# A change to a kernel

A Trainium2 kernel in raw Bass. Each change is traced through the code before it is run; then its result is given, and at the end why.

## The inputs

From the reference program:

~~~python
D_MODEL = 1024
BATCH = 1
SEQ = 1024
DEPTH = 2
BLOCK = 128
ROPE_THETA = 500000.0
ROPE_FRACTION = 4
EPS = 1e-6
CONV_CH = 512
CONV_K = 3
DIFF_HEADS = 4
DIFF_DK = 64
DIFF_DV = 128
SWA_Q_HEADS = 16
SWA_KV_HEADS = 4
SWA_HEAD_DIM = 64
SWA_WINDOW = 128
MEM_LEN = 256
XATTN_HEADS = 4
XATTN_HEAD_DIM = 128
N_GROUPS = 4
EXPERTS_PER_GROUP = 8
N_EXPERTS = N_GROUPS * EXPERTS_PER_GROUP
TOP_K = 2
EXPERT_HIDDEN = 512
A_IN = 3 * CONV_CH
DIFF_QK = DIFF_HEADS * 2 * DIFF_DK
B_IN = 2 * DIFF_QK + DIFF_HEADS * DIFF_DV
HYB_IN = A_IN + B_IN
HYB_OUT = CONV_CH + DIFF_HEADS * DIFF_DV
SWA_QW = SWA_Q_HEADS * SWA_HEAD_DIM
SWA_KVW = SWA_KV_HEADS * SWA_HEAD_DIM
SWA_IN = SWA_QW + 2 * SWA_KVW
XATTN_W = XATTN_HEADS * XATTN_HEAD_DIM
kernel_name = "hybrid_conv_diffattn_swa_sink_xmem_hmoe"
_drawn_inputs = setup_inputs
def setup_inputs(seed: int = 0) -> dict:
    key = jax.random.key(seed)
    ks = iter(jax.random.split(key, 32))
    n_even = (DEPTH + 1) // 2
    n_odd = DEPTH // 2
    f32 = jnp.float32
    def nrm(shape, scale):
        return jax.random.normal(next(ks), shape, f32) * scale
    def gain(shape):
        return 1.0 + 0.05 * jax.random.normal(next(ks), shape, f32)
    D = D_MODEL
    return {
        "x": nrm((BATCH, SEQ, D), 1.0),
        "mem": nrm((BATCH, MEM_LEN, D), 1.0),
        "mem_norm": gain((D,)),
        "mem_w_kv": nrm((D, 2 * XATTN_W), D ** -0.5),
        "norm_mix": gain((DEPTH, D)),
        "norm_xattn": gain((DEPTH, D)),
        "norm_ffn": gain((DEPTH, D)),
        "hyb_w_in": nrm((n_even, D, HYB_IN), D ** -0.5),
        "hyb_conv_w": nrm((n_even, CONV_K, CONV_CH), CONV_K ** -0.5),
        "diff_lambda": nrm((n_even, 4, DIFF_DK), 0.1),
        "diff_subln": gain((n_even, DIFF_DV)),
        "hyb_w_out": nrm((n_even, HYB_OUT, D), HYB_OUT ** -0.5),
        "swa_w_qkv": nrm((n_odd, D, SWA_IN), D ** -0.5),
        "swa_b_qkv": nrm((n_odd, SWA_IN), 0.02),
        "swa_sinks": nrm((n_odd, SWA_Q_HEADS), 0.5),
        "swa_w_out": nrm((n_odd, SWA_QW, D), SWA_QW ** -0.5),
        "swa_b_out": nrm((n_odd, D), 0.02),
        "xattn_w_q": nrm((DEPTH, D, XATTN_W), D ** -0.5),
        "xattn_w_o": nrm((DEPTH, XATTN_W, D), XATTN_W ** -0.5),
        "moe_w_group": nrm((DEPTH, D, N_GROUPS), D ** -0.5),
        "moe_b_group": nrm((DEPTH, N_GROUPS), 0.01),
        "moe_w_router": nrm((DEPTH, D, N_EXPERTS), D ** -0.5),
        "moe_b_router": nrm((DEPTH, N_EXPERTS), 0.01),
        "moe_w_gate_up": nrm((DEPTH, N_EXPERTS, D, 2 * EXPERT_HIDDEN), D ** -0.5),
        "moe_w_down": nrm((DEPTH, N_EXPERTS, EXPERT_HIDDEN, D), EXPERT_HIDDEN ** -0.5),
        "final_norm": gain((D,)),
    }
def setup_inputs(seed=0):
    import zlib
    import numpy as np
    out = dict(_drawn_inputs(seed))
    spreads = {}
    factors = {'norm_xattn': 3.13, 'swa_sinks': 5.827, 'moe_b_group': 3.819, 'moe_b_router': 3.401}
    for name, (base, spread) in spreads.items():
        noise = np.random.default_rng([zlib.crc32(name.encode()), seed]).standard_normal(out[name].shape)
        drawn = base * np.exp(spread * noise) if base else spread * noise
        out[name] = __import__('jax').numpy.asarray(drawn.astype(out[name].dtype))
    for name, factor in factors.items():
        out[name] = (out[name] * factor).astype(out[name].dtype)
    return out
~~~

## The kernel

This version passes the check below. Parts that the changes do not touch are left out, as marked.

~~~python
import math
from contextlib import ExitStack
import concourse.bass as bass
from concourse import mybir
P = 128
ALU = mybir.AluOpType
ACT = mybir.ActivationFunctionType
F32 = mybir.dt.float32
BF16 = mybir.dt.bfloat16
U32 = mybir.dt.uint32
I32 = mybir.dt.int32
AX = mybir.AxisListType.X
D = 1024
S = 1024
KD = D // P
NB = S // P
# ... lines 17 to 21 left out
NG, EPG, NE = 4, 8, 32
EH = 512
EPS = 1e-6
NEG = -1.0e30
# ... lines 26 to 45 left out
def build(nc, x, mem, mem_norm, mem_w_kv, norm_mix, norm_xattn, norm_ffn, hyb_w_in, hyb_conv_w,
# ... lines 47 to 50 left out
    with ctx:
        def sb(name, shape, dt=F32):
            return ctx.enter_context(nc.sbuf_tensor(name, shape, dt))
# ... lines 54 to 73 left out
        hT = sb("hT", [P, KD, S])
        yT = sb("yT", [P, KD, S])
        W = sb("W", [P, 14336])
        prob = sb("prob", [P, 2048])
        probT = sb("probT", [P, 1024])
        qk = sb("qk", [P, 3, S])
# ... lines 80 to 87 left out
        iota = sb("iota", [P, P])
# ... lines 89 to 118 left out
        pairs = [ctx.enter_context(nc.psum_tensor(f"pair{i}", [P, 1024], F32)) for i in range(3)]
        A, B, C = (t[:, :] for t in pairs)
        pO = ctx.enter_context(nc.psum_tensor("pO", [P, 512], F32))
        pU = ctx.enter_context(nc.psum_tensor("pU", [P, 512], F32))
# ... lines 123 to 125 left out
        w_out = W[:, 6144:14336].rearrange("p (k n) -> p k n", k=KD)
        yflat = yT[:, :, :].rearrange("p k n -> p (k n)")
# ... lines 128 to 132 left out
        s_kv = sem("memory_weights_loaded", keep=True)
        memx = yflat[:, 0:2048].rearrange("p (c n) -> p c n", c=MB)
        memT = yflat[:, 2048:4096].rearrange("p (k n) -> p k n", k=KD)
        def setup():
# ... lines 137 to 139 left out
            with nc.Block(no_gpsimd_drain=True) as block:
                @block.sync
                def _(sp):
                    small = [
                        (ident[:], constants[:, C_ID:C_ID + P]), (rot[:], constants[:, C_R:C_R + P]),
                        (iota[:], constants[:, C_IOTA:C_IOTA + P]),
# ... lines 146 to 149 left out
                    ]
                    for dst, src in small:
                        sp.dma_start(dst, src).then_inc(s_const, 16)
# ... lines 153 to 161 stand in the diff
                    nc.vector.tensor_copy(ident_b[:], ident[:])
                    nc.vector.tensor_copy(tri_b[:], prob[:, 0:128])
                    nc.vector.tensor_copy(mask_b[:, 1, :], prob[:, 128:256])
# ... lines 165 to 171 left out
                    nc.vector.tensor_reduce(lamv[:, 0:2], tmp[:, 0:128].rearrange("p (a b) -> p a b", a=2),
                                            AX, ALU.add).then_inc(lam2, 1)
                    dve.wait_ge(lam3, 1)
                    nc.vector.tensor_tensor(lamv[:, 0:1], lamv[:, 3:4], lamv[:, 2:3],
                                            ALU.subtract).then_inc(lam4, 1)
# ... lines 177 to 191 left out
                def _(act):
                    act.wait_ge(lam2, 1)
                    nc.scalar.activation(lamv[:, 2:4], lamv[:, 0:2], ACT.Exp).then_inc(lam3, 1)
        def stream(name, nblk, src, gain, feed, kin=0, w_ready=None, bias=None, dst=hT, rows=False,
# ... lines 196 to 202 left out
            ev_done = sem(name + "_evacuated")
# ... lines 204 to 215 left out
            with nc.Block(no_gpsimd_drain=True) as block:
                @block.sync
                def _(sp):
# ... lines 219 to 226 left out
                    if rows:
                        for c in range(nblk):
                            sp.wait_ge(xn_done, c + 1)
                            sp.dma_start(h_dram[c * P:(c + 1) * P, :], xn[c % 2]).then_inc(st_done[c % 2], 16)
                            if rest and c == nblk - 2:
                                sp.wait_ge(pr_done, 2 * nblk)
# ... lines 233 to 239 left out
                    if rows or final:
                        for i in range(2):
                            sp.wait_ge(st_done[i], 16 * (nblk // 2))
# ... lines 243 to 245 left out
                def _(pool):
# ... lines 247 to 263 left out
                    if rest:
                        for i in range(2):
                            pool.wait_ge(st_done[i], 16 * (nblk // 2))
                        rest.gpsimd(pool)
                    if window:
                        window_gpsimd(pool)
                @block.scalar
                def _(act):
                    for c in range(nblk):
                        if feed == "load":
                            act.wait_ge((s_x if src is xs else s_mem)[c], 16)
                        else:
                            act.wait_ge(x_done, c + 1)
                        if c:
# ... lines 278 to 283 stand in the diff
                        rest.scalar(act)
                    if window:
                        window_scalar(act)
                @block.vector
                def _(dve):
                    if final or bias is not None:
                        dve.wait_ge(gfin, 16)
                    if rest:
                        rest.prepare()
                    def evacuate(c):
                        for h in range(2):
                            dve.wait_ge(tr_done, 2 * c + h + 1)
                            g4 = gains[:, gain, 4 * h:4 * h + 4].unsqueeze(2).broadcast_to([P, 4, P])
                            nc.vector.tensor_tensor(
                                dst[:, 4 * h:4 * h + 4, c * P:(c + 1) * P],
                                C[:, 512 * h:512 * h + 512].rearrange("p (k n) -> p k n", k=4), g4,
                                ALU.mult).then_inc(ev_done, 1)
# ... lines 301 to 337 left out
                    if feed == "project":
                        for c in range(nblk):
                            produce(c)
                            if c and not final:
# ... lines 342 to 347 stand in the diff
                                produce(c)
                            if c:
                                normed(c - 1)
                            if c >= 2 and not final:
                                evacuate(c - 2)
                            if c < nblk:
                                mean_square(c)
                    if not final:
                        evacuate(nblk - 1)
                    if rest:
                        rest.vector(dve)
                    if window:
                        window_vector(dve)
                @block.tensor
                def _(pe):
                    def transposes(c):
                        pe.wait_ge(xn_done, c + 1)
                        for h in range(2):
                            if c:
                                pe.wait_ge(ev_done, 2 * (c - 1) + h + 1)
# ... lines 368 to 374 left out
                    for c in range(nblk):
                        if feed == "project":
                            if c >= 2:
                                pe.wait_ge(x_done, c - 1)
                            for h in range(2):
                                for k in range(kin):
                                    ins = nc.tensor.matmul((A, B)[c % 2][:, 512 * h:512 * h + 512],
                                                           yT[:, k, c * P:(c + 1) * P],
# ... lines 383 to 390 stand in the diff
                                project_block(pe, c - 1)
                        if pe_side:
# ... lines 393 to 400 stand in the diff
                        rest.tensor(pe)
                    if window:
                        pe.wait_ge(ev_done, 2 * nblk)
                        project_block(pe, nblk - 1)
                        window_tensor(pe)
        def strassen_stream(name, gain, w_ready, rest, bias=None, preload=None, x_ready=None):
# ... lines 407 to 422 left out
            ev_done = sem(name + "_evacuated")
# ... lines 424 to 464 left out
            with nc.Block(no_gpsimd_drain=True) as block:
                @block.sync
                def _(sp):
# ... lines 468 to 473 left out
                def _(pool):
                    def token_sums(t):
# ... lines 476 to 484 left out
                        nc.gpsimd.tensor_tensor(a(t, 0, 1), a(t, 0, 1), a(t, 1, 1), ALU.subtract).then_inc(token_sum, 1)
                        nc.gpsimd.tensor_tensor(a(t, 1, 0), a(t, 1, 0), a(t, 0, 0), ALU.subtract).then_inc(token_sum, 1)
# ... lines 487 to 499 left out
                def _(act):
# ... lines 501 to 508 left out
                def _(dve):
                    last_add = {}
                    count = [0]
                    def evacuate(c):
                        for h in range(2):
                            dve.wait_ge(tr_done, 2 * c + h + 1)
                            g4 = gains[:, gain, 4 * h:4 * h + 4].unsqueeze(2).broadcast_to([P, 4, P])
                            nc.vector.tensor_tensor(
                                hT[:, 4 * h:4 * h + 4, c * P:(c + 1) * P],
                                C[:, 512 * h:512 * h + 512].rearrange("p (k n) -> p k n", k=4), g4,
                                ALU.mult).then_inc(ev_done, 1)
# ... lines 520 to 555 left out
                    nc.vector.tensor_tensor(wb(0, 1), wb(0, 1), wb(1, 1), ALU.subtract).then_inc(weight_sum, 1)
# ... lines 557 to 560 left out
                    nc.vector.tensor_tensor(wb(1, 0), wb(1, 0), wb(0, 0), ALU.subtract).then_inc(weight_sum, 1)
# ... lines 562 to 591 left out
                def _(pe):
                    def transposes(c):
                        pe.wait_ge(xn_done, c + 1)
                        for h in range(2):
                            if c:
                                pe.wait_ge(ev_done, 2 * (c - 1) + h + 1)
# ... lines 598 to 627 left out
                        product(t, "M6")
                    pe.wait_ge(ev_done, 8)
                    pe.wait_ge(added, read_at[(NPR * NT - 5) // NPR, ORDER[(NPR * NT - 5) % NPR]])
                    rest_tensor(pe, [lambda: transposes(NB - 2), lambda: transposes(NB - 1)],
# ... lines 632 to 638 stand in the diff
                for k in range(KD):
                    ins = nc.tensor.matmul((A, B)[c // 2][:, 512 * (c % 2):512 * (c % 2) + MEM],
                                           w_out[:, k, c * P:(c + 1) * P], memT[:, k, :],
                                           start=(k == 0), stop=(k == KD - 1))
                ins.then_inc(mkv_done, 1)
            elif XH <= c < XH + MB:
                m = c - XH
                for k in range(KD):
                    ins = nc.tensor.matmul((pO, pU)[m][:, :], memT[:, k, m * P:(m + 1) * P],
                                           w_out[:, k, 512:1024], start=(k == 0), stop=(k == KD - 1))
                ins.then_inc(mkv_done, 1)
        def keep_memory_kv(act):
            for h in range(XH):
                act.wait_ge(mkv_done, h + 1)
                nc.scalar.activation(memK[:, h, :], (A, B)[h // 2][:, 512 * (h % 2):512 * (h % 2) + MEM], ACT.Copy)
# ... lines 654 to 663 left out
        def hybrid():
# ... lines 665 to 693 left out
            CH = 256
# ... lines 695 to 712 left out
            with nc.Block(no_gpsimd_drain=True) as block:
                @block.sync
                def _(sp):
# ... lines 716 to 728 left out
                    sp.dma_start(w_out[:, 0:KD - 1, :], wo[:, 0:KD - 1, :]).then_inc(s_wo[0], 16)
# ... lines 730 to 733 left out
                    sp.dma_start(w_out[:, KD - 1, :], wo[:, KD - 1, :]).then_inc(s_wo[0], 16)
                @block.tensor
                def _(pe):
# ... lines 737 to 838 left out
                def _(act):
                    def c_chunk(j, i):
                        if i % 3 == 0:
# ... lines 842 to 844 left out
                            nc.scalar.activation(conv[:, q * CH:(q + 1) * CH], pU[:, 0:CH],
                                                 ACT.Copy).then_inc(c_copied, 1)
# ... lines 847 to 858 left out
                    with act.Fori(1, 5) as j:
                        act.wait_ge(qk_product, j * 7 + 1)
                        act.wait_ge(gated, j * 4)
                        nc.scalar.activation(raw[:, 0:512], A[:, 0:512], ACT.Copy).then_inc(q_kept, 1)
                        for h in range(2):
                            act.wait_ge(o_turned, j * 2 + h + 1)
                            nc.scalar.activation(
                                yT[:, bass.ds(j + 2, 1), 512 * h:512 * h + 512].rearrange("p a n -> p (a n)"),
                                C[:, 512 * h:512 * h + 512], ACT.Copy, scale=subln[:, 0:1]).then_inc(o_stored, 1)
                        act.wait_ge(v_product, j + 1)
                        nc.scalar.activation(val[:, :], A, ACT.Copy).then_inc(v_copied, 1)
# ... lines 870 to 875 left out
                        for n in range(NB):
# ... lines 877 to 879 left out
                            nc.scalar.activation(probT[:, 0:w0], C[:, 0:w0], ACT.Copy).then_inc(copied0, 1)
# ... lines 881 to 884 left out
                    for h in range(2):
                        act.wait_ge(o_turned, 5 * 2 + h + 1)
                        nc.scalar.activation(yT[:, 7, 512 * h:512 * h + 512], C[:, 512 * h:512 * h + 512],
                                             ACT.Copy, scale=subln[:, 0:1]).then_inc(o_stored, 1)
                @block.gpsimd
                def _(pool):
                    def weight_sums(j):
# ... lines 892 to 894 left out
                        nc.gpsimd.tensor_tensor(S3, w11, w21, ALU.subtract).then_inc(weight_sum, 1)
                        nc.gpsimd.tensor_tensor(S1, w21, w22, ALU.add).then_inc(weight_sum, 1)
                        pool.wait_ge(weight_sum, j * 4 + 2)
                        nc.gpsimd.tensor_tensor(S2, S1, w11, ALU.subtract).then_inc(weight_sum, 1)
                        pool.wait_ge(weight_sum, j * 4 + 3)
                        nc.gpsimd.tensor_tensor(S4, w12, S2, ALU.subtract).then_inc(weight_sum, 1)
# ... lines 901 to 909 left out
                def _(dve):
                    def ub_chunk(j, i):
                        q, kind = i // 3, i % 3
                        c0, c1 = q * CH, (q + 1) * CH
# ... lines 914 to 979 left out
                    def turn_pairs(j, t, src, dst, turned, scale):
                        at = j * 8 + 4 * t
# ... lines 982 to 1037 left out
        NBLK, K_, V_ = 6, 4, 5
        win_w_loaded = [sem(f"win_w{b}_loaded", keep=True) for b in range(NBLK)]
        def load_window(sp, j, b):
            w_src = swa_w_qkv[0].rearrange("(k p) n -> p k n", p=P)
            if b in (K_, V_):
                c0 = (j - 1) * P + 1024 + 256 * (b - K_)
                sp.dma_start(slot[b % 3], w_src[:, :, c0:c0 + P]).then_inc(win_w_loaded[b], 16)
            else:
                for h in range(2):
                    c0 = (j - 1) * 512 + 256 * (b // 2) + 64 * (b % 2) + 128 * h
# ... lines 1048 to 1052 left out
        def window_attention():
            NS = 2 * NB
# ... lines 1055 to 1070 left out
            turned = loop_sem("win_probT_psum", NS)
# ... lines 1072 to 1075 left out
            flat = [W[:, 1024 * b:1024 * (b + 1)] for b in range(6)]
            Q = [qk[:, 0, :], qk[:, 1, :], qk[:, 2, :], flat[3]]
# ... lines 1078 to 1089 left out
            def at(j, s):
# ... lines 1091 to 1189 left out
            def on_scalar(act):
# ... lines 1191 to 1201 left out
                def store(j, s):
                    act.wait_ge(weighed, at(j, s))
                    g, n = s % 2, s // 2
                    nc.scalar.activation(yT[:, bass.ds(4 * (j - 1) + 2 * g, 2), n * P:(n + 1) * P],
                                         oT[s % 2][:, 0:256].rearrange("p (b n) -> p b n", b=2),
                                         ACT.Copy).then_inc(o_stored, 1)
                for j in (1, 2):
                    act.wait_ge(turned, j * NS)
# ... lines 1210 to 1227 left out
            def on_gpsimd(pool):
                for j in (1, 2):
                    for s in range(NS):
                        w, i = width(s), s % 2
                        pool.wait_ge(inverted, at(j, s))
# ... lines 1233 to 1235 left out
            def on_vector(dve):
                def maxima(j, s):
                    w, i, g = width(s), s % 2, s % 2
                    dve.wait_ge(scored, at(j, s))
                    dve.wait_ge(exped, at(j, s - 2))
                    nc.vector.tensor_reduce(nmax[:, i, :], SC[i][:, :, 0:w], AX, ALU.max,
                                            negate=True).then_inc(max_step, 1)
                    dve.wait_ge(max_step, at(j, s))
# ... lines 1244 to 1246 left out
                    dve.wait_ge(maxed, at(j, s))
                    dve.wait_ge(sunk_e, at(j, s - 2))
# ... lines 1249 to 1251 left out
                def reciprocals(j, s):
                    i = s % 2
                    dve.wait_ge(exped, at(j, s))
                    dve.wait_ge(sunk_e, at(j, s))
                    nc.vector.tensor_tensor(psum_[:, i, :], psum_[:, i, :], sinkx[:, 2 + i, :],
                                            ALU.add).then_inc(summed, 1)
                    dve.wait_ge(summed, at(j, s))
                    dve.wait_ge(normed, at(j, s - 2))
                    nc.vector.reciprocal(rsum[:, i, :], psum_[:, i, :]).then_inc(inverted, 1)
                for j in (1, 2):
                    for t in range(5):
                        first = j * 20 + 4 * t
                        parts = [(Kd[0], 0, 64), (Kd[1], 64, 128)] if t == K_ else [(Q[t], 0, P)]
# ... lines 1265 to 1289 left out
                    for s in range(NS):
# ... lines 1291 to 1295 left out
                        dve.wait_ge(turned, at(j, s))
                        dve.wait_ge(weighed, at(j, s - 1))
# ... lines 1298 to 1308 left out
        def cross_attention(l):
# ... lines 1310 to 1325 left out
            Q = [qflat[:, 512 * i:512 * (i + 1)] for i in range(4)]
# ... lines 1327 to 1333 left out
            def on_sync(sp, products):
                sp.wait_ge(*products)
                load_out_matrix(xattn_w_o[l], 1 + 2 * l)(sp)
                if l == 0:
                    sp.wait_ge(zeroed, 1)
                    for r0, r1 in unwritten:
                        sp.dma_start(y_dram[r0:r1, :], zero_rows[0:r1 - r0, :]).then_inc(cleared, 16)
# ... lines 1341 to 1414 left out
            def on_scalar(act):
                def keep_queries(s):
                    act.wait_ge(chunk, s + 1)
                    wait(act, scored, s - 3)
                    nc.scalar.activation(Q[s % 4], pU[:, :], ACT.Copy, scale=float(P) ** -0.5).then_inc(q_ready, 1)
# ... lines 1420 to 1428 left out
                def store(s):
                    act.wait_ge(o_turned, s + 1)
                    nc.scalar.activation(yT[:, s // 2, 512 * (s % 2):512 * (s % 2) + 512], pU[:, :],
                                         ACT.Copy).then_inc(o_stored, 1)
# ... lines 1433 to 1437 left out
                for s in range(NS):
                    act.wait_ge(turned0, s + 1)
                    wait(act, weighed, s)
                    nc.scalar.activation(probT[:, 0:512], C[:, 0:512], ACT.Copy).then_inc(copied0, 1)
# ... lines 1442 to 1472 left out
        NL = NG + NE
        NLP = 64
        wr = W[:, 12288:12288 + KD * NLP].rearrange("p (k n) -> p k n", k=KD)
        rb = W[:, 12288 + KD * NLP:12288 + KD * NLP + NL]
        router_loaded = [sem(f"route{l}_loaded", keep=True) for l in range(2)]
        def load_router(sp, l):
            ld = router_loaded[l]
            sp.dma_start(wr[:, :, 0:NG], moe_w_group[l].rearrange("(k p) n -> p k n", p=P)).then_inc(ld, 16)
            sp.dma_start(wr[:, :, NG:NG + NE],
                         moe_w_router[l].rearrange("(k p) n -> p k n", p=P)).then_inc(ld, 16)
            sp.dma_start(rb[:, 0:NG], moe_b_group[l].partition_broadcast(P)).then_inc(ld, 16)
            sp.dma_start(rb[:, NG:NG + NE], moe_b_router[l].partition_broadcast(P)).then_inc(ld, 16)
        ROUND = 1.5 * 2.0 ** 23
        class Routing:
            def __init__(self, l):
                self.l = l
                n_ = f"route{l}"
                self.logits_done, self.logits_kept = sem(n_ + "_logitsT"), sem(n_ + "_logitsT_copied")
# ... lines 1491 to 1496 stand in the diff
                self.ranked = sem(n_ + "_ranks")
                self.item_cols, self.item_rows = sem(n_ + "_item_experts"), sem(n_ + "_item_experts_row")
                self.items_known = sem(n_ + "_item_experts_known")
                self.slot_sides = sem(n_ + "_slot_onehots")
                self.listed = sem(n_ + "_slot_list")
                self.tile_sides, self.first_listed = sem(n_ + "_tile_onehots"), sem(n_ + "_first_slots")
                self.first_kept = sem(n_ + "_first_slots_kept")
                self.first_ps = B[:, 512:514]
# ... lines 1505 to 1511 stand in the diff
                half = qk[:, :, :].rearrange("p a n -> p (a n)")
                self.slot_oh = half[:, 0:1024].bitcast(BF16).rearrange("p (i n) -> p i n", i=2 * NB)
                self.tile_oh = half[:, 1024:1536].bitcast(BF16).rearrange("p (i n) -> p i n", i=2 * NB)
                self.tile_p = half[:, 1536:2048].bitcast(BF16).rearrange("p (i n) -> p i n", i=2 * NB)
                self.tile_c = half[:, 2048:2560].bitcast(BF16).rearrange("p (i n) -> p i n", i=2 * NB)
                self.item_e = yflat[:, 0:3]
# ... lines 1518 to 1525 left out
                    load_first_gate_up(sp, self.l, c)
            def load_behind_projection(self, sp):
                load_first_gate_up(sp, self.l, 3)
# ... lines 1529 to 1563 stand in the diff
                nc.tensor.matmul(self.ranks, tri_b[:], self.both_b, start=True, stop=False)
                for b in range(NB - 1):
                    n = NB - 1 - b
                    ins = nc.tensor.matmul(
                        self.ranks[:, (b + 1) * NE:].rearrange("p (n e) -> p n e", e=NE), ones_b[:],
                        self.both_b[:, b * NE:(b + 1) * NE].unsqueeze(1).broadcast_to([P, n, NE]),
# ... lines 1570 to 1591 left out
            def prepare(self):
                nc.vector.memset(wr[:, :, NL:NLP], 0.0)
                nc.vector.tensor_scalar(self.starts, iota[:, 0:NTT], float(TS), None, ALU.mult)
                for i in range(2):
# ... lines 1596 to 1607 stand in the diff
            def rooms(self):
                at = [4]
                def room(*shape):
                    n = math.prod(shape)
                    v = yflat[:, at[0]:at[0] + n]
                    at[0] += n
                    if len(shape) == 2:
                        return v.rearrange("p (a b) -> p a b", a=shape[0])
                    if len(shape) == 3:
                        return v.rearrange("p (a b c) -> p a b c", a=shape[0], b=shape[1])
                    return v
                self.at = at
                self.lgt = room(NB, NL)
                self.emask, self.eeq, self.ecand = room(NB, NE), room(NB, NE), room(NB, NE)
# ... lines 1622 to 1645 stand in the diff
                key, kle = room(3, NE), room(3, NE)
                upto = key[:, 0:2, :]
                both_n, most, back, back_rows, gap = (room(1) for _ in range(5))
                kid, wide_l = room(3), room(1)
                where, far = room(NB, NE), room(NB, NE)
                mine = room(2, NB, NE)
                posf, rem, t128, shift = room(NP), room(NP), room(NP), room(NP)
# ... lines 1653 to 1694 stand in the diff
                then(nc.vector.tensor_tensor(w1, w1, gsum, ALU.mult))
                then(nc.vector.reciprocal(wgt[:, 0, :], w1))
                nc.vector.tensor_tensor(wgt[:, 1, :], wgt[:, 0, :], pe2, ALU.mult)
# ... lines 1698 to 1705 left out
                for i in range(2):
                    ins = nc.vector.tensor_tensor_scan(upto[:, i, :], ones_b[:, 0:NE], items[:, i, :], 0.0,
# ... lines 1708 to 1724 left out
                nc.vector.tensor_scalar(item_e[:, 0:2], kid[:, 0:2], float(NE - 1), None, ALU.min).then_inc(self.item_cols, 1)
# ... lines 1726 to 1754 left out
                for i in range(2):
                    b = slice(NB * i, NB * i + NB)
                    nc.vector.tensor_tensor(self.slot_oh[:, b, :], iota_bc(NB, TS), bc(rem[:, b], TS),
                                            ALU.is_equal).then_inc(self.slot_sides, 1)
                then(nc.vector.tensor_scalar(shift, t128, 0.5, -0.5 * SLOTS * TS, ALU.mult, ALU.add))
                then(nc.vector.tensor_scalar(shift, shift, 0.0, None, ALU.max))
                nc.vector.tensor_tensor(pos_u[:, :, :].rearrange("p i c -> p (i c)"), posf, shift, ALU.subtract)
                dve.wait_ge(self.first_listed, 1)
                nc.vector.tensor_copy(icol[:, :], self.first_ps).then_inc(self.first_kept, 1)
                then(nc.vector.tensor_tensor(self.tile_oh, bc(t128, NTT),
                                             starts.unsqueeze(1).broadcast_to([P, NP, NTT]), ALU.is_equal))
                nc.vector.tensor_scalar(self.tile_p, self.tile_oh, pidx, None, ALU.mult)
                nc.vector.tensor_tensor(self.tile_c, self.tile_oh, bc(blk, NTT), ALU.mult).then_inc(self.tile_sides, 1)
                dve.wait_ge(self.listed, 1)
                nc.vector.tensor_copy(slots[0:TS, :], self.list_ps)
# ... lines 1770 to 1775 stand in the diff
        gu_s = hT
        dn_s = yflat[:, 4096:8192].rearrange("p (k n) -> p k n", k=4)
        gul_loaded = [[sem(f"moe{l}_wide_gate_up_loaded{c}", keep=True) for c in range(4)] for l in range(2)]
# ... lines 1779 to 1783 left out
        xg_l, xg_s = yflat[:, 0:1024], prob[0:HS, 0:1024]
# ... lines 1785 to 1797 left out
        def experts(l, behind=None):
# ... lines 1799 to 1826 left out
            with nc.Block(no_gpsimd_drain=True) as block:
                @block.sync
                def _(sp):
# ... lines 1830 to 1863 left out
                def _(pool):
                    def gather_l(at, count):
                        nc.gpsimd.tensor_copy(icol[:, 0:1], slots[:, bass.ds(at, 1)]).then_inc(idx_l, 1)
# ... lines 1867 to 1869 left out
                    def gather_s(at, count):
                        nc.gpsimd.tensor_copy(icol[0:HS, 1:2], slots[0:HS, bass.ds(at, 1)]).then_inc(idx_s, 1)
# ... lines 1872 to 1880 left out
                def _(pe):
# ... lines 1882 to 1977 left out
                def _(act):
# ... lines 1979 to 1981 left out
                    def silu_half(i):
                        act.wait_ge(gus_used, i * 4)
                        nc.scalar.activation(gate_s, pO[HS:2 * HS, :], ACT.Silu).then_inc(silu_s, 1)
                    def keep_hidden_wide(i):
                        act.wait_ge(hl_turned, i)
                        nc.scalar.activation(ht_l.rearrange("p f n -> p (f n)"), pU[:, :], ACT.Copy).then_inc(hl_ready, 1)
                    def store_wide(i):
                        act.wait_ge(dnl_used, i * 2)
                        act.wait_ge(yl_stored, i * 16)
                        nc.scalar.activation(y_l[:, 0:512], B[:, 0:512], ACT.Copy).then_inc(yl0, 1)
# ... lines 1992 to 1994 left out
                    def store_half(i):
                        act.wait_ge(dns_used, i * 2 + 4)
                        act.wait_ge(ys_stored, i * 32)
                        nc.scalar.activation(y_s, pO[:, :], ACT.Copy).then_inc(ys_copied, 1)
# ... lines 1999 to 2019 left out
                def _(dve):
# ... lines 2021 to 2035 left out
                    def hide_half(i):
                        dve.wait_ge(silu_s, i)
                        nc.vector.tensor_tensor(hidden_s, gate_s, pO[0:HS, :], ALU.mult).then_inc(hid_s, 1)
                    def keep_hidden_half(i):
                        dve.wait_ge(hs_turned, i)
                        nc.vector.tensor_copy(ht_s.rearrange("p f n -> p (f n)"), pU[:, 0:256]).then_inc(hs_ready, 1)
                    def keep_y(i):
                        dve.wait_ge(dnl_used, i * 2)
                        dve.wait_ge(yl_stored, i * 16)
                        nc.vector.tensor_copy(y_l[:, 512:1024], B[:, 512:1024]).then_inc(yl1, 1)
# ... lines 2046 to 2150 left out
~~~

## The check

Each version is built for the chip and then run in the instruction-level simulator with its race detector on. The run must end, and the outputs must be finite and agree with the reference within bounds. A version can fail by a data race, a semaphore race, a deadlock, NaN or inf, wrong values, a read of memory that it has not written, or a refusal by the build. The simulator fills memory that was never written with NaN and refuses most reads of bytes that still belong to an earlier tile.

## Change 1, to the kernel above

~~~diff
--- before.py
+++ after.py
@@ -153,9 +153,9 @@
                     assert len(small) == 7
                     for c in range(MB):
                         sp.dma_start(memx[:, c, :], mem[0, c * P:(c + 1) * P, :]).then_inc(s_mem[c], 16)
+                    sp.dma_start(w_out, mem_w_kv.rearrange("(k p) n -> p k n", p=P)).then_inc(s_kv, 16)
                     for c in range(NB):
                         sp.dma_start(xs[:, c, :], x[0, c * P:(c + 1) * P, :]).then_inc(s_x[c], 16)
-                    sp.dma_start(w_out, mem_w_kv.rearrange("(k p) n -> p k n", p=P)).then_inc(s_kv, 16)
                 @block.vector
                 def _(dve):
                     dve.wait_ge(s_const, 112)
@@ -278,6 +278,8 @@
                             act.wait_ge(ss_done, c)
                         nc.scalar.activation(tmp[:, :], src[:, c, :], ACT.Square,
                                              accum_out=ssum[:, c:c + 1]).then_inc(ss_done, 1)
+                        if rest and c == nblk - 3:
+                            rest.keep_logits(act, 0)
                     if act_tail:
                         act_tail(act)
                     if rest:
@@ -342,6 +344,10 @@
                                 evacuate(c - 1)
                             mean_square(c)
                             normed(c)
+                            if rest and c == nblk - 3:
+                                rest.choose_group(dve, 0)
+                            if rest and c == nblk - 2:
+                                rest.choose_experts(dve, 0)
                     else:
                         for c in range(nblk + 1):
                             if c < nblk:
@@ -383,8 +389,13 @@
                                                            w_out[:, k, 512 * h:512 * h + 512],
                                                            start=(k == 0), stop=(k == kin - 1))
                                 ins.then_inc(pr_done, 1)
+                            if rest and c == nblk - 3:
+                                pe.wait_ge(ev_done, nblk)
+                                rest.logits(pe, 0)
                             if c and not final:
                                 transposes(c - 1)
+                            if rest and c == nblk - 3:
+                                rest.turn_logits(pe, 0)
                         elif not final:
                             transposes(c)
                             if window and c:
@@ -393,8 +404,8 @@
                             pe_side(pe, c)
                     if feed == "project" and not final:
                         if rest:
-                            pe.wait_ge(ev_done, nblk)
-                            rest.logits(pe, 0)
+                            pe.wait_ge(ev_done, 2 * nblk - 4)
+                            rest.logits(pe, 1)
                         transposes(nblk - 1)
                     if rest:
                         pe.wait_ge(ev_done, 2 * nblk)
@@ -632,7 +643,7 @@
                                 [(added, v)], (ev_done, 2 * NB))
         mkv_done = sem("memkv_product", keep=True)
         def memory_kv(pe, block):
-            c = block - 2
+            c = block
             if c == 0:
                 pe.wait_ge(s_kv, 16)
             if 0 <= c < XH:
@@ -1491,6 +1502,7 @@
                 self.turned = sem(n_ + "_logits")
                 self.step = sem(n_ + "_step")
                 self.prepared = sem(n_ + "_prepared")
+                self.parts = ((0, 4), (4, 6), (6, 8))
                 self.halves, self.starts, self.blk = raw[:, 256:320], raw[:, 320:320 + NTT], raw[:, 384:384 + 2 * NB]
                 self.group_exp, self.pair_exp = sem(n_ + "_group_exp"), sem(n_ + "_pair_exp")
                 self.chosen = sem(n_ + "_onehots")
@@ -1505,7 +1517,7 @@
                 first = probT[:, 128:192].bitcast(BF16).rearrange("p (s i n) -> p s i n", s=4, i=2 * NB)
                 self.first_oh, self.first_p, self.first_c = first[:, 0], first[:, 1], first[:, 2]
                 self.logT = val[:, :]
-                self.R = (pO[:, 0:NB // 2 * NL], B[:, 512:512 + NB // 2 * NL])
+                self.R = (pO[:, 0:4 * NL], B[:, 512:512 + 2 * NL], pO[:, 0:2 * NL])
                 self.ranks, self.counts = A[:, 0:NB * NE], B[:, 0:NE]
                 self.list_ps, self.item_ps = A[:, 512:512 + NTT], C[0:1, 0:NTT]
                 self.both_b = probT[:, 0:128].bitcast(BF16)
@@ -1529,35 +1541,37 @@
                 load_first_down(sp, self.l)
             def sync(self, sp):
                 l = self.l
-                sp.wait_ge(self.logits_done, 2)
+                sp.wait_ge(self.logits_done, 3)
                 sp.wait_ge(self.items_known, 1)
                 e = sp.value_load(tile_e[0:1, SLOTS:SLOTS + 1], min_val=0, max_val=NE - 1)
                 for c in range(4):
                     sp.dma_start(hT[:, 2 * c:2 * c + 2, :], gate_up_rows(l, e, c)).then_inc(gus_loaded[l][c], 16)
                 for c in range(2):
                     sp.dma_start(dn_s[:, 2 * c:2 * c + 2, :], down_rows(l, e, c)).then_inc(dns_loaded[l][c], 16)
-            def logits(self, pe, h):
-                if h == 0:
+            def logits(self, pe, i):
+                c0, c1 = self.parts[i]
+                if i == 0:
                     pe.wait_ge(router_loaded[self.l], 64)
                     pe.wait_ge(self.prepared, 1)
                 else:
-                    pe.wait_ge(self.logits_kept, 1)
+                    pe.wait_ge(self.logits_kept, i)
                 for k in range(KD):
                     r0 = 64 * (k % 2)
-                    ins = nc.tensor.matmul(pU[r0:r0 + NLP, :], wr[:, k, :], hT[:, k, 512 * h:512 * h + 512],
+                    ins = nc.tensor.matmul(pU[r0:r0 + NLP, 0:(c1 - c0) * P], wr[:, k, :], hT[:, k, c0 * P:c1 * P],
                                            start=(k < 2), stop=(k >= KD - 2))
                 ins.then_inc(self.logits_done, 1)
-            def turn_logits(self, pe, h):
-                pe.wait_ge(self.logits_kept, h + 1)
-                for c in range(4 * h, 4 * h + 4):
-                    ins = nc.tensor.matmul(self.R[h][:, (c - 4 * h) * NL:(c - 4 * h + 1) * NL], self.logT[:, c * P:(c + 1) * P],
+            def turn_logits(self, pe, i):
+                c0, c1 = self.parts[i]
+                pe.wait_ge(self.logits_kept, i + 1)
+                for c in range(c0, c1):
+                    ins = nc.tensor.matmul(self.R[i][:, (c - c0) * NL:(c - c0 + 1) * NL], self.logT[:, c * P:(c + 1) * P],
                                            self.halves[:, 0:NL], start=True, stop=True)
                 ins.then_inc(self.turned, 1)
             def tensor(self, pe):
-                self.turn_logits(pe, 0)
-                self.logits(pe, 1)
                 self.turn_logits(pe, 1)
-                pe.wait_ge(self.chosen, 2)
+                self.logits(pe, 2)
+                self.turn_logits(pe, 2)
+                pe.wait_ge(self.chosen, 3)
                 for b in range(NB):
                     ins = nc.tensor.matmul(self.counts, ones_b[:], self.both_b[:, b * NE:(b + 1) * NE],
                                            start=(b == 0), stop=(b == NB - 1))
@@ -1596,12 +1610,15 @@
                     nc.vector.tensor_scalar(self.blk[:, i * NB:(i + 1) * NB], tok_id[:, :], tok_id[:, 0:1], None,
                                             ALU.subtract)
                 nc.vector.tensor_tensor(self.halves, ident[:, 0:64], ident[:, 64:128], ALU.add).then_inc(self.prepared, 1)
+            def keep_logits(self, act, i):
+                c0, c1 = self.parts[i]
+                act.wait_ge(self.logits_done, i + 1)
+                nc.scalar.activation(self.logT[:, c0 * P:c1 * P], pU[:, 0:(c1 - c0) * P],
+                                     ACT.Copy).then_inc(self.logits_kept, 1)
             def scalar(self, act):
-                for h in range(2):
-                    act.wait_ge(self.logits_done, h + 1)
-                    nc.scalar.activation(self.logT[:, 512 * h:512 * h + 512], pU[:, :],
-                                         ACT.Copy).then_inc(self.logits_kept, 1)
-                act.wait_ge(self.group_exp, 2)
+                self.keep_logits(act, 1)
+                self.keep_logits(act, 2)
+                act.wait_ge(self.group_exp, 3)
                 nc.scalar.activation(self.gexp, self.gexp, ACT.Exp).then_inc(self.group_exp, 1)
                 act.wait_ge(self.pair_exp, 1)
                 nc.scalar.activation(self.pe2, self.pe2, ACT.Exp).then_inc(self.pair_exp, 1)
@@ -1622,24 +1639,67 @@
                 assert at[0] >= 1024
                 self.gexp, self.pe2 = room(NB, NG), room(NB)
                 return room
+            def rooms_of_choice(self):
+                room = self.room
+                self.done = 0
+                self.gmax, self.gsum, self.gmin = room(NB), room(NB), room(NB)
+                self.geq, self.gcand, self.goh, self.gneg = (room(NB, NG) for _ in range(4))
+                self.top, self.low = room(2, NB), room(2, NB)
+                self.oneh = room(2, NB, NE)
+            def then(self, dve, ins):
+                self.done += 1
+                ins.then_inc(self.step, 1)
+                dve.wait_ge(self.step, self.done)
+            def first_of_max(self, dve, values, best, eq, cand, least, onehot, n):
+                m = values.shape[1]
+                self.then(dve, nc.vector.tensor_tensor(eq, values, best.unsqueeze(2).broadcast_to([P, m, n]), ALU.is_equal))
+                self.then(dve, nc.vector.scalar_tensor_tensor(cand, eq, -1000.0, iota[:, 0:n].unsqueeze(1).broadcast_to([P, m, n]),
+                                                              ALU.mult, ALU.add))
+                self.then(dve, nc.vector.tensor_reduce(least, cand, AX, ALU.min))
+                self.then(dve, nc.vector.tensor_tensor(onehot, cand, least.unsqueeze(2).broadcast_to([P, m, n]), ALU.is_equal))
+            def choose_group(self, dve, i):
+                c0, c1 = self.parts[i]
+                b, m = slice(c0, c1), c1 - c0
+                if i == 0:
+                    dve.wait_ge(router_loaded[self.l], 64)
+                dve.wait_ge(self.turned, i + 1)
+                self.then(dve, nc.vector.tensor_tensor(
+                    self.lgt[:, b, :], self.R[i].rearrange("p (c n) -> p c n", c=m),
+                    rb.unsqueeze(1).broadcast_to([P, m, NL]), ALU.add))
+                glog, elog = self.lgt[:, b, 0:NG], self.lgt[:, b, NG:NL]
+                self.then(dve, nc.vector.tensor_reduce(self.gmax[:, b], glog, AX, ALU.max))
+                nc.vector.tensor_tensor(self.gexp[:, b, :], glog, self.gmax[:, b].unsqueeze(2).broadcast_to([P, m, NG]),
+                                        ALU.subtract).then_inc(self.group_exp, 1)
+                self.first_of_max(dve, glog, self.gmax[:, b], self.geq[:, b], self.gcand[:, b], self.gmin[:, b],
+                                  self.goh[:, b], NG)
+                self.then(dve, nc.vector.tensor_scalar(self.gneg[:, b], self.goh[:, b], -NEG, NEG, ALU.mult, ALU.add))
+                self.then(dve, nc.vector.tensor_tensor(
+                    self.emask[:, b, :].rearrange("p c (g e) -> p c g e", g=NG),
+                    elog.rearrange("p c (g e) -> p c g e", g=NG),
+                    self.gneg[:, b].unsqueeze(3).broadcast_to([P, m, NG, EPG]), ALU.add))
+            def choose_experts(self, dve, i):
+                c0, c1 = self.parts[i]
+                b = slice(c0, c1)
+                for j in range(2):
+                    self.then(dve, nc.vector.tensor_reduce(self.top[:, j, b], self.emask[:, b], AX, ALU.max))
+                    self.first_of_max(dve, self.emask[:, b], self.top[:, j, b], self.eeq[:, b], self.ecand[:, b],
+                                      self.low[:, j, b], self.oneh[:, j, b], NE)
+                    if j == 0:
+                        self.then(dve, nc.vector.scalar_tensor_tensor(self.emask[:, b], self.oneh[:, 0, b], 3.0 * NEG,
+                                                                      self.emask[:, b], ALU.mult, ALU.add))
+                nc.vector.tensor_tensor(
+                    self.both_b[:, c0 * NE:c1 * NE].rearrange("p (c e) -> p c e", c=c1 - c0),
+                    self.oneh[:, 0, b], self.oneh[:, 1, b], ALU.add).then_inc(self.chosen, 1)
             def vector(self, dve):
                 room = self.room
-                done = [0]
-                NP, H = 2 * NB, NB // 2
+                NP = 2 * NB
                 def then(ins):
-                    done[0] += 1
-                    ins.then_inc(self.step, 1)
-                    dve.wait_ge(self.step, done[0])
+                    self.then(dve, ins)
                 def bc(ap, n):
                     return ap.unsqueeze(2).broadcast_to([P, ap.shape[1], n])
                 def iota_bc(n, m):
                     return iota[:, 0:m].unsqueeze(1).broadcast_to([P, n, m])
-                lgt, gexp, pe2 = self.lgt, self.gexp, self.pe2
-                gmax, gsum, gmin = room(NB), room(NB), room(NB)
-                geq, gcand, goh, gneg = (room(NB, NG) for _ in range(4))
-                emask, eeq, ecand = self.emask, self.eeq, self.ecand
-                top, low = room(2, NB), room(2, NB)
-                oneh = room(2, NB, NE)
+                gexp, pe2, gsum, top, oneh = self.gexp, self.pe2, self.gsum, self.top, self.oneh
                 w1 = room(NB)
                 spare, full, lfrom, pick, hop = room(NE), room(NE), room(NE), room(NE), room(NE)
                 items, before = room(2, NE), room(2, NE)
@@ -1653,42 +1713,12 @@
                 starts, blk = self.starts, self.blk
                 assert self.at[0] <= 4096
                 item_e, pidx = self.item_e, tok_id[:, 0:1]
-                ld = router_loaded[self.l]
-                dve.wait_ge(ld, 64)
-                def first_of_max(values, best, eq, cand, least, onehot, n):
-                    then(nc.vector.tensor_tensor(eq, values, bc(best, n), ALU.is_equal))
-                    then(nc.vector.scalar_tensor_tensor(cand, eq, -1000.0, iota_bc(H, n), ALU.mult, ALU.add))
-                    then(nc.vector.tensor_reduce(least, cand, AX, ALU.min))
-                    then(nc.vector.tensor_tensor(onehot, cand, bc(least, n), ALU.is_equal))
-                def choose(h):
-                    b = slice(H * h, H * h + H)
-                    dve.wait_ge(self.turned, h + 1)
-                    then(nc.vector.tensor_tensor(
-                        lgt[:, b, :], self.R[h].rearrange("p (c n) -> p c n", c=H),
-                        rb.unsqueeze(1).broadcast_to([P, H, NL]), ALU.add))
-                    glog, elog = lgt[:, b, 0:NG], lgt[:, b, NG:NL]
-                    then(nc.vector.tensor_reduce(gmax[:, b], glog, AX, ALU.max))
-                    nc.vector.tensor_tensor(gexp[:, b, :], glog, bc(gmax[:, b], NG), ALU.subtract).then_inc(self.group_exp, 1)
-                    first_of_max(glog, gmax[:, b], geq[:, b], gcand[:, b], gmin[:, b], goh[:, b], NG)
-                    then(nc.vector.tensor_scalar(gneg[:, b], goh[:, b], -NEG, NEG, ALU.mult, ALU.add))
-                    then(nc.vector.tensor_tensor(
-                        emask[:, b, :].rearrange("p c (g e) -> p c g e", g=NG),
-                        elog.rearrange("p c (g e) -> p c g e", g=NG),
-                        gneg[:, b].unsqueeze(3).broadcast_to([P, H, NG, EPG]), ALU.add))
-                    for i in range(2):
-                        then(nc.vector.tensor_reduce(top[:, i, b], emask[:, b], AX, ALU.max))
-                        first_of_max(emask[:, b], top[:, i, b], eeq[:, b], ecand[:, b], low[:, i, b], oneh[:, i, b], NE)
-                        if i == 0:
-                            then(nc.vector.scalar_tensor_tensor(emask[:, b], oneh[:, 0, b], 3.0 * NEG, emask[:, b],
-                                                                ALU.mult, ALU.add))
-                    nc.vector.tensor_tensor(
-                        self.both_b[:, H * h * NE:H * (h + 1) * NE].rearrange("p (c e) -> p c e", c=H),
-                        oneh[:, 0, b], oneh[:, 1, b], ALU.add).then_inc(self.chosen, 1)
-                choose(0)
-                choose(1)
+                for i in (1, 2):
+                    self.choose_group(dve, i)
+                    self.choose_experts(dve, i)
                 then(nc.vector.tensor_tensor(pe2, top[:, 1, :], top[:, 0, :], ALU.subtract))
                 dve.sem_inc(self.pair_exp, 1)
-                dve.wait_ge(self.group_exp, 3)
+                dve.wait_ge(self.group_exp, 4)
                 then(nc.vector.tensor_reduce(gsum, gexp, AX, ALU.add))
                 dve.wait_ge(self.pair_exp, 2)
                 then(nc.vector.tensor_scalar(w1, pe2, 1.0, None, ALU.add))
@@ -1770,6 +1800,7 @@
         def routing(l):
             r = Routing(l)
             r.room = r.rooms()
+            r.rooms_of_choice()
             return r
         gu_l = W[:, 0:8192].rearrange("p (k n) -> p k n", k=KD)
         dn_l = W[:, 8192:12288].rearrange("p (k n) -> p k n", k=4)
~~~

### Trace

1. Hunks in diff order.
 - setup: the `w_out` load (`s_kv`) is issued before the `xs` loads.
 - ACT stream loop: `keep_logits(act, 0)` after the Square of c=5 (`logits_done`, pU, `logT`, `logits_kept`).
 - DVE project loop: `choose_group(dve, 0)` at c=5, `choose_experts(dve, 0)` at c=6 (yflat rooms, `both_b`, `step`, `group_exp`, `chosen`).
 - PE loop: at c=5 `ev_done` >= 8, `logits(pe, 0)`, `transposes(4)`, `turn_logits(pe, 0)` (pU, pO).
 - PE after the loop: `ev_done` >= 12, `logits(pe, 1)`.
 - `memory_kv`: c = block instead of block - 2.
 - Routing: three parts (0,4), (4,6), (6,8); R = pO 144 columns, B[512:584], pO 72 columns.
 - `sync`, `tensor`, `scalar`: counts 2 to 3, `group_exp` 2 to 3.
 - `rooms_of_choice`, `then`, `first_of_max`, `choose_*`: new methods; `vector` runs parts 1 and 2, then waits `group_exp` 4.

2. Memory K/V. Can block 0 run before its data? PE waits `s_kv` >= 16 at c == 0, and that semaphore has a single DMA, so 16 means all landed. c runs 0..5 in blocks 0..5: four K products in A and B, two V products in pO and pU. Each has its own half or bank as before, and `keep_memory_kv` waits `mkv_done` h+1. The DMA order in setup does not matter because each x and mem chunk has its own semaphore. How `memT` is completed before this stream stands in omitted lines; the shift adds no printed hazard.

3. Deadlock at c=5? PE projects block 5 (needs `x_done` >= 4) and waits `ev_done` >= 8. Evacuation of block 3 is in DVE iteration 4, fed by `transposes(3)` in PE iteration 4, so the wait is met. `logits(0)` wants `prepared`, incremented at the head of the DVE stream, and `router_loaded` 64, whose issue point is not printed. ACT does Square 5 once `x_done` >= 6, which needs only projection 5, already issued. It then copies pU once `logits_done` >= 1. PE issues `transposes(4)` before waiting `logits_kept` >= 1, so DVE's `evacuate(4)` is fed and it reaches `choose_group(0)`, which waits `turned` >= 1. PE then turns the logits. No cycle among the printed waits.

4. Are the hT columns ready? `logits(0)` reads columns 0:512, blocks 0..3, with 8 evacuations counted. `logits(1)` reads 512:768, blocks 4 and 5, with 12 = 2*8-4. `logits(2)` reads 768:1024 after `pe.wait_ge(ev_done, 2 * nblk)`. All match.

5. PSUM reuse. `logits(1)` overwrites pU after `logits_kept` >= 1, `logits(2)` after 2. R[2] lies on R[0] in pO: DVE reads R[0] in its iteration 5, before `evacuate(7)`, and PE waits `ev_done` 16 before `tensor`. R[1] is in B's second bank, where block 7's projection was; `produce(7)` precedes `evacuate(7)` on DVE and its result led through normalization and transpose to `ev_done` 16. Widths: 4*36 = 144 and 2*36 = 72 fp32, inside one bank.

6. Counts. `group_exp`: DVE adds 1 for each of three parts, ACT waits 3, adds 1, DVE waits 4. `chosen` reaches 3 and PE waits 3. `step` continues in `self.done`, reset once per Routing object with its own semaphore. `logits_done` reaches 3 for SP. These agree.

7. The moved DVE writes: where do the rooms lie? `room` slices `yflat`, and `yflat` is `yT` flattened, k outermost with 1024 columns each. From `at = [4]`:
 - lgt 8*36 = 288: 4..292
 - emask 256: 292..548
 - eeq 256: 548..804
 - ecand 256: 804..1060 (so `assert at[0] >= 1024` holds)
 - gexp 1060..1092, pe2 1092..1100
 - gmax, gsum, gmin 1100..1124; geq, gcand, goh, gneg 1124..1252; top, low 1252..1284; oneh 1284..1796.

 Projection reads `yT[:, k, c * P:(c + 1) * P]`, which for k=0 is yflat 128c..128c+128 and for k=1 is 1024+128c onward. Formerly every write to these rooms was in `vector`, after `evacuate(nblk - 1)`, which follows every projection. That protection is gone for part 0.

8. `choose_group(0)` at c=5. By data flow block 5's projection has been consumed by `produce(5)`; blocks 6 and 7 may be pending, reading 768..1024 and 1792..2048. Part 0 writes lgt 4..148, emask 292..420, gexp 1060..1076, gmax 1100..1104, gmin 1116..1120, and first quarters and halves of geq..gneg within 1124..1236. None reaches 768..1024 or 1792. This part is disjoint from pending reads.

9. `choose_experts(0)` at c=6. Block 6 is consumed by `produce(6)`; block 7 may be pending, reading 896..1024 (k=0) and 1920..2048 (k=1). Writes:
 - eeq[0:4]: 548..676, clear
 - oneh[0,0:4]: 1284..1412, oneh[1,0:4]: 1540..1668, clear
 - ecand[0:4]: 804..932.

 The last meets block 7's stationary operand in 896..932, on all 128 partitions: the tail of ecand block 2 (868..900) and all of ecand block 3 (900..932).

10. Is projection 7 ordered before that write? PE iteration 7 needs `x_done` >= 6, met by `produce(5)`, and is issued after `transposes(5)`. Before `choose_experts(0)`, DVE has gone through `produce(6)`, `evacuate(5)` (needs `tr_done` 12, from `transposes(5)`, before projection 7), `mean_square(6)` and `normed(6)`. The `choose_experts` body waits only on `self.step`, DVE's own. ACT's Square 6 depends on `x_done` 7 and not on block 7. SP's `pr_done` 2*nblk wait gates SP's loads and block 7's store, after the block 6 store. The body of `produce` is omitted, but its block c needs only that block's sums, which sit in the other of A and B from block 7. So nothing printed orders PE's read of 896..932 with DVE's write, in either direction. The Trainium skill says engines run in parallel and synchronize only through semaphores.

11. Remaining part: `both_b` is probT[:,0:128] and `logT` is `val`; projection reads neither, and other uses in the stream body are in omitted lines. The GpSimd and PSUM rules are untouched, since the new ops are on DVE, ACT and PE.

12. Ranking. The counts, PSUM reuse and c=5 handshake hold. The unordered pair is the ecand write of part 0 in DVE iteration 6 against PE's projection of block 7. In time the matmuls may well finish first, leaving the values right, but a race detector looks for an ordering edge, and none is found. The forecast is a data race on yT, reported before any output is compared.

Verdict before the run: it fails with a data race (chance of passing: 6 in 100).

### Result

The version failed with a data race.

~~~text
RaceCondition: Single-core race (core 0)
WRITE(yT) without proper synchronization with prior op READ(yT) which is PE instruction #1921, but this WRITE is only synchronized with PE instructions through #1916.
Prior Instruction I-3577 :  PE Matmult out=[dt.float32@pair1_set+512:[[1024, 128], [1, 512]]] in=[dt.float32@W_set+6656:[[14336, 128], [1, 512]], dt.float32@yT_set+896:[[8192, 128], [1, 128]]] start_tensor_calc=True stop_tensor_calc=False tile_size=(128, 128) tile_position=(0, 0) 
Current Instruction I-3200 : DVE TensorScalarPtr wait:S[route0_step]>=10 out=[dt.float32@yT_set+804:[[8192, 128], [1, 128]]] in=[dt.float32@yT_set+548:[[8192, 128], [1, 128]], -1000, dt.float32@iota_set:[[128, 128], [0, 4], [1, 32]]] op0=AluOpType.mult reverse0=False op1=AluOpType.add reverse1=False apply_transpose=False is_tensor_scalar_addr=False is_scalar_tensor_tensor=True is_tensor_tensor_scan=False negate_second_output=False  update:S[route0_step]++1
~~~

## Trying a fix

Steps 9 and 10 found this fault: the write at yT+804 is part 0's `ecand`; PE #1921 reads block 7's operand at yT+896, whereas DVE is synchronized through #1916. Before `choose_experts(dve, 0)`, DVE must wait for all sixteen `pr_done` increments; moving `ecand` would disturb the room layout.

~~~diff
--- before.py
+++ after.py
@@ -348,4 +348,5 @@
                                 rest.choose_group(dve, 0)
                             if rest and c == nblk - 2:
+                                dve.wait_ge(pr_done, 2 * nblk)
                                 rest.choose_experts(dve, 0)
                     else:
~~~

The last `pr_done` increment follows block 7's final matmul, so every projection read of `yT` precedes the expert choice. PE needs only `x_done` >= 6 and `transposes(5)` to get there, both fed before the new wait, so no cycle arises. `choose_group` at c=5 stays clear of pending reads. The remaining risk is a hidden second fault, chiefly the earlier write of `both_b` or another omitted user of the shared scratch. Chance of passing: 85 in 100.

The patched version passed the check.

The pass confirms that the added wait supplies the missing order; the patched version was not run on a chip. It cures the fault with little excess: the maximum and equality ahead of the `ecand` write also wait. Given up is the overlap of `choose_experts(dve, 0)` with block 7's projection. "PE needs only" rests in part on left-out lines; of the printed waits, `transposes(5)` asks for `ev_done` >= 10, which `evacuate(4)` in DVE iteration 5 gives before the new wait.

## Why change 1 failed

The rule comes from the Trainium skill, page "Trainium Architecture — The Big Picture": engines synchronize only through semaphores, so a write on one engine needs a wait that covers, directly or through other waits, another engine's earlier read of the same bytes. Before the change `choose(0)` stood in `vector`, after `evacuate(nblk - 1)`, hence after every projection. A chip has the same missing order, so block 7's projection could read routing values; not run.

The trace in hindsight. The forecast was right, and steps 9 and 10 decided it. Step 8 has one false phrase, "first quarters and halves of geq..gneg": part 0 is blocks 0..3 of 8, so each of the four gets its first half, 16 of 32 columns; the bound 1124..1236 stands. Step 7 says that every earlier write to these rooms was in `vector`; ACT also wrote gexp and pe2, in `scalar`, but only after waiting on `group_exp` and `pair_exp` from `vector`, so the ordering it drew holds. Step 9's list of writes leaves out top, low and the emask update, which lie in 1252..1284 and 292..420, clear of block 7's columns. Step 11's reason does not serve for the PSUM rules, since DVE, ACT and PE are the engines that access PSUM; step 5 carries that part. Step 10 left open the omitted body of `produce`; the message settles that it supplied no order with the read. Step 3's router load, step 2's `memT` and step 11's other uses of probT and val rested on left-out lines. The patched version keeps those parts, and its pass shows no fault there in the simulator.

To carry over. When work is moved from after a pipelined loop into it, lay out its scratch buffers in columns and compare them with what later trips still read or write on other engines; where they overlap, look for a wait that covers that access. Here a wait for block 5's transposes did not cover block 7's projection.
